# A change to a kernel

A Trainium2 kernel in Tile for eight cores. Each change is traced through the code before it is run; then its result is given, and at the end why.

## The inputs

From the reference program:

~~~python
D_MODEL = 1024
BATCH = 1
SEQ = 1024
DEPTH = 2
MIX_WIDTH = D_MODEL
LRU_WIDTH = MIX_WIDTH // 2
LRU_HEADS = 8
LRU_HEAD_DIM = LRU_WIDTH // LRU_HEADS
LRU_CONV_WIDTH = 4
LRU_C = 8.0
SB_HEADS = 8
SB_HEAD_DIM = (MIX_WIDTH - LRU_WIDTH) // SB_HEADS
SB_WIDTH = SB_HEADS * SB_HEAD_DIM
Q_BLOCK = 128
IN_PROJ_WIDTH = 2 * LRU_WIDTH + 3 * SB_WIDTH
CONF_WIDTH = D_MODEL
CONF_CONV_WIDTH = 31
D_FF = 4 * D_MODEL
RMS_EPS = 1e-6
LN_EPS = 1e-5
N_EVEN = (DEPTH + 1) // 2
N_ODD = DEPTH // 2
kernel_name = "hybrid_rglru_stickbreak_conformer_trunk"
~~~

The reference program's inputs, by name, type and shape, before any split over the cores:

~~~text
x: bfloat16 [1, 1024, 1024]
ev_norm_g: bfloat16 [1, 1024]
ev_w_in: bfloat16 [1, 1024, 2560]
ev_conv_w: bfloat16 [1, 4, 512]
ev_conv_b: bfloat16 [1, 512]
ev_gate_a_w: bfloat16 [1, 8, 64, 64]
ev_gate_a_b: bfloat16 [1, 512]
ev_gate_x_w: bfloat16 [1, 8, 64, 64]
ev_gate_x_b: bfloat16 [1, 512]
ev_lam: bfloat16 [1, 512]
ev_w_out: bfloat16 [1, 1024, 1024]
od_norm_g: bfloat16 [1, 1024]
od_pw1_w: bfloat16 [1, 1024, 2048]
od_pw1_b: bfloat16 [1, 2048]
od_dw_w: bfloat16 [1, 31, 1024]
od_dw_b: bfloat16 [1, 1024]
od_ln_g: bfloat16 [1, 1024]
od_ln_b: bfloat16 [1, 1024]
od_pw2_w: bfloat16 [1, 1024, 1024]
od_pw2_b: bfloat16 [1, 1024]
mlp_norm_g: bfloat16 [2, 1024]
mlp_w1: bfloat16 [2, 1024, 4096]
mlp_w2: bfloat16 [2, 4096, 1024]
final_g: bfloat16 [1024]
~~~

## The kernel

This version passes the check below.

~~~python
from concourse import mybir
import concourse.bass as bass
from concourse.kernels.custom_comms.mesh import tile_mesh_allgather_device, tile_mesh_alltoall_device
A8 = ("core_a", "core_b", "hbm")
RG = [list(range(8))]
AL = mybir.AluOpType
AF = mybir.ActivationFunctionType
AX = mybir.AxisListType
BF = mybir.dt.bfloat16
F32 = mybir.dt.float32
I32 = mybir.dt.int32
NEG = -30000.0
def input_shard_spec():
    return {
        "ev_conv_w": (None, None, A8), "ev_conv_b": (None, A8),
        "ev_gate_a_w": (None, A8, None, None), "ev_gate_x_w": (None, A8, None, None),
        "ev_gate_a_b": (None, A8), "ev_gate_x_b": (None, A8), "ev_lam": (None, A8),
        "od_dw_w": (None, None, A8), "od_dw_b": (None, A8),
        "mlp_w1": (None, None, A8), "mlp_w2": (None, A8, None),
    }
def kernel(tc, ins, outs):
    nc = tc.nc
    out = outs[0]
    V, S, T, G, D = nc.vector, nc.scalar, nc.tensor, nc.gpsimd, nc.sync
    pid = nc.partition_id()
    x = ins["x"][0]
    with tc.sbuf_pool(name="const", bufs=1) as cp, \
            tc.sbuf_pool(name="work", bufs=2) as wp, \
            tc.psum_pool(name="psum", bufs=1) as pp:
        def big(name):
            return pp.tile([128, 512], F32, name=name, tag="big", bufs=5)
        def small(shape, dt, name):
            return pp.tile(shape, dt, name=name, tag="small", bufs=2)
        def ct(shape, dt, name):
            return cp.tile(shape, dt, name=name)
        idb = ct([128, 128], BF, "idb")
        G.memset(idb[:], 0.0)
        G.affine_select(out=idb[:], in_=idb[:], compare_op=AL.not_equal, fill=1.0, base=0, pattern=[[-1, 128]], channel_multiplier=1)
        idf = ct([128, 128], F32, "idf")
        G.memset(idf[:], 0.0)
        G.affine_select(out=idf[:], in_=idf[:], compare_op=AL.not_equal, fill=1.0, base=0, pattern=[[-1, 128]], channel_multiplier=1)
        mhalf = ct([128, 4], F32, "mhalf")
        V.memset(mhalf[:], -0.5)
        ones = ct([128, 128], BF, "ones")
        V.memset(ones[:], 1.0)
        onesf = ct([128, 128], F32, "onesf")
        V.memset(onesf[:], 1.0)
        ones1k = ct([128, 128], BF, "ones1k")
        V.memset(ones1k[:], 1.0 / 1024)
        low = ct([128, 128], BF, "low")
        G.affine_select(out=low[:], in_=ones[:], compare_op=AL.is_gt, fill=0.0, base=0, pattern=[[-1, 128]], channel_multiplier=1)
        mneg = ct([128, 128], BF, "mneg")
        zero = ct([128, 128], BF, "zero")
        V.memset(zero[:], 0.0)
        G.affine_select(out=mneg[:], in_=zero[:], compare_op=AL.is_gt, fill=NEG, base=0, pattern=[[1, 128]], channel_multiplier=-1)
        xt = [wp.tile([128, 4, 1024], BF, name=f"xt{h}", tag="exB", bufs=2) for h in range(2)]
        def load_x(h):
            for j in range(4):
                r0 = 512 * h + 128 * j
                D.dma_start(out=xt[h][:, j, :], in_=x[r0:r0 + 128, :])
        rowg = ct([8, 128], BF, "rowg")
        rows = ct([8, 128], BF, "rows")
        V.memset(rows[:], 0.0)
        rowb = ct([96, 128], BF, "rowb")
        wi = cp.tile([128, 8, 5, 64], BF, name="wi", tag="wi")
        w_in = ins["ev_w_in"][0].rearrange("(k p) f -> p k f", p=128)
        D.dma_start(out=rowg[:], in_=ins["ev_norm_g"][0].rearrange("(k p) -> k p", p=128))
        load_x(0)
        for pos, seg in enumerate((1, 0, 2, 3, 4)):
            (S if pos < 2 else G).dma_start(out=wi[:, :, pos, :], in_=w_in[:, :, bass.ds(pid * 64 + 512 * seg, 64)])
        D.dma_start(out=rows[0:4, 0:64], in_=ins["ev_conv_w"][0])
        D.dma_start(out=rows[4:5, 0:64], in_=ins["ev_conv_b"][:, :])
        D.dma_start(out=rows[5:6, 0:64], in_=ins["ev_gate_a_b"][:, :])
        D.dma_start(out=rows[5:6, 64:128], in_=ins["ev_gate_x_b"][:, :])
        D.dma_start(out=rows[6:7, 0:64], in_=ins["ev_lam"][:, :])
        gw = ct([64, 128], BF, "gw")
        D.dma_start(out=gw[:, 0:64], in_=ins["ev_gate_a_w"][0, 0])
        D.dma_start(out=gw[:, 64:128], in_=ins["ev_gate_x_w"][0, 0])
        load_x(1)
        D.dma_start(out=rowb[0:1, :], in_=ins["od_pw1_b"][:, bass.ds(pid * 128, 128)])
        D.dma_start(out=rowb[1:2, :], in_=ins["od_pw1_b"][:, bass.ds(pid * 128 + 1024, 128)])
        D.dma_start(out=rowb[2:3, :], in_=ins["od_dw_b"][:, :])
        D.dma_start(out=rowb[3:34, :], in_=ins["od_dw_w"][0])
        gr = {"ev": 8}
        r0 = 34
        for nm, ap in (("m0", ins["mlp_norm_g"][0]), ("od", ins["od_norm_g"][0]),
                       ("m1", ins["mlp_norm_g"][1]), ("lg", ins["od_ln_g"][0]), ("lb", ins["od_ln_b"][0]),
                       ("pb", ins["od_pw2_b"][0]), ("fg", ins["final_g"])):
            D.dma_start(out=rowb[r0:r0 + 8, :], in_=ap.rearrange("(k p) -> k p", p=128))
            gr[nm] = 32 + r0
            r0 += 8
        wo = cp.tile([128, 8, 1024], BF, name="wo", tag="wo")
        for q in range(4):
            for hf in range(2):
                D.dma_start(out=wo[64 * hf:64 * hf + 64, 2 * q:2 * q + 2], in_=ins["ev_w_out"][0][512 * hf + 128 * q:512 * hf + 128 * q + 128, :].rearrange("(r p) f -> p r f", p=64))
        pw1 = ct([128, 8, 2, 128], BF, "pw1")
        pw2 = ct([128, 8, 1024], BF, "pw2")
        w1 = [ct([128, 8, 512], BF, "w1_0")]
        w2 = [ct([128, 4, 1024], BF, "w2_0")]
        def load_mlp(l):
            s1 = ins["mlp_w1"][l].rearrange("(k p) f -> p k f", p=128)
            s2 = ins["mlp_w2"][l].rearrange("(k p) f -> p k f", p=128)
            for q in range(4):
                D.dma_start(out=w1[l][:, 2 * q:2 * q + 2], in_=s1[:, 2 * q:2 * q + 2])
            for q in range(4):
                D.dma_start(out=w2[l][:, q:q + 1], in_=s2[:, q:q + 1])
        load_mlp(0)
        pw = ins["od_pw1_w"][0].rearrange("(k p) f -> p k f", p=128)
        for s in range(2):
            D.dma_start(out=pw1[:, :, s, :], in_=pw[:, :, bass.ds(pid * 128 + 1024 * s, 128)])
        p2 = ins["od_pw2_w"][0].rearrange("(k p) f -> p k f", p=128)
        for q in range(8):
            D.dma_start(out=pw2[:, q:q + 1], in_=p2[:, q:q + 1])
        vec = ct([128, 128], F32, "vec")
        warm = ct([1, 1], F32, "warm")
        S.activation(out=warm[:], in_=onesf[0:1, 0:1], func=AF.Square)
        gps = small([128, 8], BF, "gps")
        T.transpose(gps[:], rowg[:], idb[0:8, 0:8])
        V.tensor_copy(vec[:, 8:16], gps[:])
        def vec_early():
            vps = small([128, 8], BF, "vps")
            T.transpose(vps[:], rows[:], idb[0:8, 0:8])
            V.tensor_copy(vec[:, 0:8], vps[:])
        def rsqrt(v, shape, name):
            y = wp.tile(shape, F32, name=name + "y")
            t = wp.tile(shape, F32, name=name + "t")
            V.tensor_scalar(out=t[:].bitcast(I32), in0=v.bitcast(I32), scalar1=1, scalar2=None, op0=AL.logical_shift_right)
            V.tensor_scalar(out=y[:].bitcast(I32), in0=t[:].bitcast(I32), scalar1=-1.0, scalar2=1597463007.0, op0=AL.mult, op1=AL.add)
            for _ in range(2):
                V.tensor_tensor(out=t[:], in0=y[:], in1=y[:], op=AL.mult)
                V.scalar_tensor_tensor(out=t[:], in0=t[:], scalar=-0.5, in1=v, op0=AL.mult, op1=AL.mult)
                V.scalar_tensor_tensor(out=y[:], in0=t[:], scalar=1.5, in1=y[:], op0=AL.add, op1=AL.mult)
            return y
        wtap = ct([128, 32], BF, "wtap")
        V.memset(wtap[:, 31:32], 0.0)
        def vec_late():
            vps2 = small([128, 96], BF, "vps2")
            T.transpose(vps2[:, 0:90], rowb[0:90, :], idb[0:90, 0:90])
            V.tensor_copy(vec[:, 32:122], vps2[:, 0:90])
            V.tensor_scalar(out=bg2[:], in0=vc(33), scalar1=0.5, scalar2=None, op0=AL.mult)
        def vc(i, n=1):
            return vec[:, i:i + n]
        wprep = cp.tile([128, 4608], BF, name="wprep", tag="wprep")
        whi = wprep[:, 0:2560].rearrange("p (k s f) -> p k s f", k=8, s=5)
        wlo = wprep[:, 2560:4608].rearrange("p (k s f) -> p k s f", k=8, s=4)
        def w_hi(p0, p1, act, ks=range(8)):
            for k in ks:
                if act:
                    S.activation(out=whi[:, k, p0:p1], in_=wi[:, k, p0:p1], func=AF.Copy, scale=vc(8 + k))
                else:
                    V.tensor_scalar(out=whi[:, k, p0:p1], in0=wi[:, k, p0:p1], scalar1=vc(8 + k), scalar2=None, op0=AL.mult)
        def w_lo(p0, p1, eng):
            for k in range(8):
                eng.scalar_tensor_tensor(out=wlo[:, k, p0:p1], in0=wi[:, k, p0:p1], scalar=vc(8 + k), in1=whi[:, k, p0:p1], op0=AL.mult, op1=AL.subtract)
        c8 = ct([128, 4], F32, "c8")
        bg2 = ct([128, 1], F32, "bg2")
        def prep_c8():
            S.activation(out=c8[:, 0:1], in_=vc(6), func=AF.Softplus, scale=-1.0)
            V.tensor_scalar(out=c8[:, 1:2], in0=c8[:, 0:1], scalar1=4.0, scalar2=None, op0=AL.mult)
            V.tensor_scalar(out=c8[:, 2:3], in0=c8[:, 0:1], scalar1=-4.0, scalar2=None, op0=AL.mult)
            V.tensor_scalar(out=c8[:, 3:4], in0=vc(5), scalar1=0.5, scalar2=None, op0=AL.mult)
        xr = [ct([128, 8, 64], F32, f"xr{h}") for h in range(2)]
        xT = [wp.tile([128, 8, 512], BF, name=f"xT{h}", tag="exA", bufs=2) for h in range(2)]
        qT = [ct([64, 512], BF, f"qT{h}") for h in range(2)]
        kT = [ct([64, 512], BF, f"kT{h}") for h in range(2)]
        vt = [ct([128, 4, 64], BF, f"vt{h}") for h in range(2)]
        xe = [ct([128, 515], F32, f"xe{h}") for h in range(2)]
        V.memset(xe[0][:, 0:3], 0.0)
        hs = [ct([64, 512], F32, f"hs{h}") for h in range(2)]
        Y = [ct([128, 8, 64], BF, f"Y{h}") for h in range(2)]
        sss = {}
        def tr_x(h, j):
            tp = small([128, 8, 128], BF, "tp")
            for k in range(8):
                T.transpose(tp[:, k, :], xt[h][:, j, k * 128:(k + 1) * 128], idb[:])
            V.tensor_copy(xT[h][:, :, j * 128:(j + 1) * 128], tp[:])
        def stats(h, js=range(4)):
            ss = sss[h] = wp.tile([128, 4], F32, name="ss")
            for j in js:
                junk = wp.tile([128, 1024], BF, name="junk", tag="t2k", bufs=8)
                S.activation(out=junk[:], in_=xt[h][:, j, :], func=AF.Square, accum_out=ss[:, j:j + 1])
        def stats_pe(h, js):
            ss = sss[h]
            gm = small([128, 4, 128], F32, "gm")
            for j in js:
                c = slice(j * 128, (j + 1) * 128)
                for k in range(8):
                    T.matmul(gm[:, j, :], lhsT=xT[h][:, k, c], rhs=xT[h][:, k, c], start=(k == 0), stop=(k == 7))
            for j in js:
                junk = wp.tile([128, 128], F32, name="dgr", bufs=4)
                V.scalar_tensor_tensor(out=junk[:], in0=gm[:, j, :], scalar=1.0, in1=idf[:], op0=AL.mult, op1=AL.mult, accum_out=ss[:, j:j + 1])
        rss, rbs = {}, {}
        def rstd(h):
            ss = sss[h]
            G.tensor_scalar(out=ss[:], in0=ss[:], scalar1=1.0 / 1024, scalar2=1e-6, op0=AL.mult, op1=AL.add)
            rs = rss[h] = wp.tile([128, 4], F32, name="rs")
            G.tensor_tensor(out=rs[:], in0=ss[:], in1=mhalf[:], op=AL.pow)
            dgs4 = []
            for j in range(4):
                dg = wp.tile([128, 128], F32, name="dgr", bufs=4)
                V.tensor_scalar(out=dg[:], in0=idf[:], scalar1=rs[:, j:j + 1], scalar2=None, op0=AL.mult)
                dgs4.append(dg)
            yield
            rp = small([128, 512], F32, "rp")
            for j in range(4):
                T.matmul(rp[:, j * 128:(j + 1) * 128], lhsT=onesf[:], rhs=dgs4[j][:], start=True, stop=True)
            rbs[h] = wp.tile([128, 512], F32, name="rb", tag="rb", bufs=2)
            S.copy(rbs[h][:], rp[:])
        def two(h, name, s0):
            p = big(name)
            for i, w in enumerate((whi, wlo)):
                for k in range(8):
                    T.matmul(p[:], lhsT=w[:, k, s0:s0 + 2, :].rearrange("p a b -> p (a b)"), rhs=xT[h][:, k, :],
                             start=(i == 0 and k == 0), stop=(i == 1 and k == 7))
                yield p
        def proj_pr(h):
            for pr in two(h, "pr", 0):
                yield
            if h == 1:
                V.tensor_copy(xe[1][:, 0:3], xe[0][:, 512:515])
            V.tensor_tensor(out=xe[h][:, 3:515], in0=pr[:], in1=rbs[h][:], op=AL.mult)
        def proj_qkv(h):
            for qk in two(h, "qk", 2):
                yield
            rb = rbs[h]
            V.tensor_tensor(out=qT[h][:], in0=qk[0:64, :], in1=rb[0:64, :], op=AL.mult)
            V.tensor_tensor(out=kT[h][:], in0=qk[64:128, :], in1=rb[64:128, :], op=AL.mult)
            if h == 1:
                yield
            vp = small([128, 4, 64], F32, "vp")
            for j in range(4):
                for k in range(8):
                    T.matmul(vp[:, j, :], lhsT=xT[h][:, k, j * 128:(j + 1) * 128], rhs=whi[:, k, 4, :], start=(k == 0), stop=(k == 7))
            V.tensor_tensor(out=vt[h][:], in0=vp[:], in1=rss[h][:].unsqueeze(2).broadcast_to([128, 4, 64]), op=AL.mult)
            V.tensor_copy(xr[h][:], xT[h][:, :, bass.ds(pid * 64, 64)])
        xcs = {}
        def lru_conv(h):
            xc = xcs[h] = wp.tile([64, 512], F32, name="xcf", tag="t2k", bufs=8)
            V.tensor_scalar(out=xc[:], in0=xe[h][0:64, 0:512], scalar1=vec[0:64, 0:1], scalar2=vec[0:64, 4:5], op0=AL.mult, op1=AL.add)
            for k in range(1, 4):
                if k == 2:
                    yield
                V.scalar_tensor_tensor(out=xc[:], in0=xe[h][0:64, k:k + 512], scalar=vec[0:64, k:k + 1], in1=xc[:], op0=AL.mult, op1=AL.add)
            xb = xbs[h] = wp.tile([64, 512], BF, name="xcb", tag="t1k", bufs=4)
            V.tensor_copy(xb[:], xc[:])
        xbs = {}
        def lru_gate(h):
            gt = gts[h] = pp.tile([128, 512], F32, name="gt", tag="av", bufs=1)
            T.matmul(gt[:], lhsT=gw[:], rhs=xbs[h][:], start=True, stop=True)
        gts = {}
        ges = {}
        def lru_ge(h):
            ge = ges[h] = wp.tile([64, 512], F32, name="ge", tag="t2k", bufs=8)
            S.activation(out=ge[:], in_=xe[h][64:128, 3:515], func=AF.Gelu_apprx_tanh)
        def lru_a(h):
            xc, gt = xcs[h], gts[h]
            tr = wp.tile([64, 512], F32, name="tr", tag="t2k", bufs=8)
            S.activation(out=tr[:], in_=gt[0:64, :], func=AF.Tanh, scale=0.5, bias=c8[0:64, 3:4])
            th = wp.tile([64, 512], F32, name="th", tag="t2k", bufs=8)
            S.activation(out=th[:], in_=tr[:], func=AF.Tanh, scale=c8[0:64, 1:2], bias=c8[0:64, 1:2])
            a = wp.tile([64, 512], F32, name="a", tag="t2k", bufs=8)
            S.activation(out=a[:], in_=tr[:], func=AF.Exp, scale=c8[0:64, 2:3], bias=c8[0:64, 2:3])
            w = wp.tile([64, 512], F32, name="w", tag="t2k", bufs=8)
            V.tensor_tensor(out=w[:], in0=a[:], in1=a[:], op=AL.mult)
            V.scalar_tensor_tensor(out=w[:], in0=w[:], scalar=1.0, in1=th[:], op0=AL.add, op1=AL.mult)
            yield
            ti = wp.tile([64, 512], F32, name="ti", tag="t2k", bufs=8)
            S.activation(out=ti[:], in_=gt[64:128, :], func=AF.Tanh, scale=0.5, bias=c8[64:128, 3:4])
            V.scalar_tensor_tensor(out=ti[:], in0=ti[:], scalar=1.0, in1=xc[:], op0=AL.add, op1=AL.mult)
            yield
            S.activation(out=w[:], in_=w[:], func=AF.Sqrt, scale=0.25)
            V.tensor_tensor(out=w[:], in0=w[:], in1=ti[:], op=AL.mult)
            V.tensor_tensor_scan(out=hs[h][:], data0=a[:], data1=w[:], initial=0.0 if h == 0 else hs[0][:, 511:512], op0=AL.mult, op1=AL.add)
            if h == 1:
                lru_ge(h)
            V.tensor_tensor(out=Y[h][0:64].rearrange("p a b -> p (a b)"), in0=ges[h][:], in1=hs[h][:], op=AL.mult)
        def attn_a(h):
            nb = 4 * h + 4
            st = {}
            run = None
            for b in reversed(range(nb)):
                off = max(0, (b - 4 * h) * 128)
                wd = 512 - off
                z = big("z")
                diag = b >= 4 * h
                T.matmul(z[:, 0:wd], lhsT=kT[b // 4][:, (b % 4) * 128:(b % 4 + 1) * 128], rhs=qT[h][:, off:512], start=True, stop=not diag)
                if diag:
                    T.matmul(z[:, 0:128], lhsT=idb[:], rhs=mneg[:], start=False, stop=True)
                sp = wp.tile([128, 512], BF, name="sp", bufs=8)
                ls = wp.tile([128, 512], BF, name="ls", bufs=8)
                S.activation(out=sp[:, 0:wd], in_=z[:, 0:wd], func=AF.Softplus, scale=0.125)
                S.activation(out=ls[:, 0:wd], in_=z[:, 0:wd], func=AF.Softplus, scale=-0.125)
                st[b] = (off, sp, ls, run)
                sts[h] = st
                if b:
                    if run is None:
                        run = (sp, off)
                    else:
                        rt, ro = run
                        nr = wp.tile([128, 512], BF, name="nr", bufs=7)
                        V.tensor_tensor(out=nr[:, ro - off:wd], in0=sp[:, ro - off:wd], in1=rt[:, 0:512 - ro], op=AL.add)
                        if ro > off:
                            V.tensor_copy(nr[:, 0:ro - off], sp[:, 0:ro - off])
                        run = (nr, off)
                yield
            sts[h] = st
        sts = {}
        def attn_b(h, ahead):
            nb = 4 * h + 4
            st = sts[h]
            av = pp.tile([128, 512], F32, name="av", tag="av", bufs=1)
            ars = {}
            def head(b):
                off, sp, ls, run = st[b]
                wd = 512 - off
                ar = ars[b] = big("ar")
                T.matmul(ar[:, 0:wd], lhsT=idb[:], rhs=ls[:, 0:wd], start=True, stop=False)
                T.matmul(ar[:, 0:wd], lhsT=low[:], rhs=sp[:, 0:wd], start=False, stop=run is None)
                if run is not None:
                    rt, ro = run
                    T.matmul(ar[:, ro - off:wd], lhsT=ones[:], rhs=rt[:, 0:512 - ro], start=False, stop=True)
            for b in range(nb - 1, nb - 1 - ahead, -1):
                head(b)
            yield
            for b in reversed(range(nb)):
                off = st[b][0]
                wd = 512 - off
                wt = wp.tile([128, 512], BF, name="wt", tag="t1k", bufs=4)
                S.activation(out=wt[:, 0:wd], in_=ars.pop(b)[:, 0:wd], func=AF.Exp, scale=-1.0)
                if b >= ahead:
                    head(b - ahead)
                T.matmul(av[64:128, off:512], lhsT=vt[b // 4][:, b % 4, :], rhs=wt[:, 0:wd], start=(b == nb - 1), stop=(b == 0), skip_group_check=True)
                yield
            V.tensor_copy(Y[h][64:128].rearrange("p a b -> p (a b)"), av[64:128, :])
            yield
        yT = {}
        def mix_send(h):
            yT[h] = wp.tile([128, 8, 64], BF, name="yT")
            tile_mesh_alltoall_device(tc, yT[h][:], Y[h][:], replica_groups=RG)
        def mix_out(h):
            o = big("o")
            for m in range(8):
                for r in range(8):
                    T.matmul(o[:, m * 64:(m + 1) * 64], lhsT=wo[:, r, m * 128:(m + 1) * 128], rhs=yT[h][:, r, :], start=(r == 0), stop=(r == 7))
                if m == 3:
                    yield
            V.tensor_tensor(out=xr[h][:].rearrange("p a b -> p (a b)"), in0=xr[h][:].rearrange("p a b -> p (a b)"), in1=o[:], op=AL.add)
        def gb(nm):
            return vec[:, gr[nm]:gr[nm] + 8].unsqueeze(2).broadcast_to([128, 8, 64])
        def sumsq_bcast(h, name):
            sq = wp.tile([128, 8, 64], BF, name="sqs", tag="t1k", bufs=4)
            S.activation(out=sq[:], in_=xr[h][:], func=AF.Square)
            p = small([128, 64], F32, name)
            for m in range(8):
                T.matmul(p[:], lhsT=ones[:], rhs=sq[:, m, :], start=(m == 0), stop=(m == 7))
            return p
        def rstd_bcast(sq, eps, name):
            p = small([128, 64], F32, "ssc")
            for m in range(8):
                T.matmul(p[:], lhsT=ones1k[:], rhs=sq[:, m, :], start=(m == 0), stop=(m == 7))
            v = wp.tile([128, 64], F32, name="rv")
            V.tensor_scalar(out=v[:], in0=p[:], scalar1=eps, scalar2=None, op0=AL.add)
            return rsqrt(v[:], [128, 64], "rq")
        xas, r2s, rcvs = {}, {}, {}
        class Sends:
            def __init__(self, outs_, stream=None):
                self.cm = tc.collective(replica_groups=RG, shared_outs=outs_, sems=len(outs_), stream=stream)
                self.cc = self.cm.__enter__()
                self.n = 0
            def send(self, dst, src, **pat):
                sem = self.cc.sems[self.n]
                self.n += 1
                inc = self.cc.remote_dma_broadcast_einops(dst, src, remote_sem=sem, **pat)
                self.cc.wait_inc(sem, inc, acquire=[dst])
            def close(self):
                self.cm.__exit__(None, None, None)
        def mlp_send(h, l):
            xg = wp.tile([128, 8, 64], BF, name="xg")
            xa = xas[h] = wp.tile([128, 8, 8, 64], BF, name="xa", tag="exA", bufs=2)
            s = Sends([xa[:, 0:4], xa[:, 4:8]])
            for q in range(2):
                c = slice(4 * q, 4 * q + 4)
                V.tensor_tensor(out=xg[:, c], in0=xr[h][:, c], in1=gb("m%d" % l)[:, c], op=AL.mult)
                s.send(xa[:, c], xg[:, c], repeat="R p m f -> S p m R f")
            s.close()
        def mlp_stat(h):
            ssp = sumsq_bcast(h, "ssp")
            r2s[h] = wp.tile([128, 64], F32, name="r2")
            V.tensor_scalar(out=r2s[h][:], in0=ssp[:], scalar1=1.0 / 1024, scalar2=1e-6, op0=AL.mult, op1=AL.add)
            V.reciprocal(r2s[h][:], r2s[h][:])
        def mlp_mm(h, l, split=False):
            xa = xas[h]
            act = wp.tile([128, 4, 512], BF, name="act")
            dve = (h, l) == (0, 0)
            act_busy = [dve] * 3 + [False]
            for mt in range(4):
                p = big("p1")
                for k in range(8):
                    T.matmul(p[:], lhsT=w1[l][:, k, mt * 128:(mt + 1) * 128], rhs=xa[:, k].rearrange("p a b -> p (a b)"), start=(k == 0), stop=(k == 7))
                rl = wp.tile([128, 512], F32, name="rl", tag="t2k", bufs=8)
                if act_busy[mt]:
                    V.tensor_scalar(out=rl[:], in0=p[:], scalar1=0.0, scalar2=None, op0=AL.max)
                else:
                    S.activation(out=rl[:], in_=p[:], func=AF.Relu)
                V.tensor_tensor(out=act[:, mt, :], in0=rl[:], in1=rl[:], op=AL.mult)
                yield
            part = wp.tile([128, 8, 8, 64], BF, name="part", tag="exB", bufs=2)
            rcvs[h] = wp.tile([128, 8, 8, 64], BF, name="rcv", tag="exC", bufs=2)
            ps = {}
            def mm2(m, mts):
                if m not in ps:
                    ps[m] = big("p2")
                for mt in mts:
                    T.matmul(ps[m][:], lhsT=w2[l][:, mt, m * 128:(m + 1) * 128], rhs=act[:, mt, :], start=(mt == 0), stop=(mt == 3))
            mm2(0, range(3))
            mm2(1, range(3))
            for m in range(8):
                mm2(m, (3,) if m < 2 else range(4))
                p = ps.pop(m)
                dst = part[:, m].rearrange("p a b -> p (a b)")
                if m % 2:
                    V.tensor_copy(dst, p[:])
                else:
                    S.copy(dst, p[:])
                if split and m == 3:
                    s = Sends([rcvs[h][:, 0:4], rcvs[h][:, 4:8]])
                if split and m % 4 == 3:
                    s.send(rcvs[h][:, m - 3:m + 1], part[:, m - 3:m + 1], rearrange="R p m S f -> S p m R f")
                yield
            if split:
                s.close()
            else:
                tile_mesh_alltoall_device(tc, rcvs[h][:], part[:], "R p m S f -> S p m R f", replica_groups=RG)
        def mlp_fin(h, l):
            p = big("red")
            for r in range(8):
                T.matmul(p[:], lhsT=idb[:], rhs=rcvs[h][:, :, r, :], start=(r == 0), stop=(r == 7))
            red = wp.tile([128, 8, 64], F32, name="red", tag="t2k", bufs=8)
            V.tensor_tensor(out=red[:], in0=p[:].rearrange("p (a b) -> p a b", a=8), in1=r2s[h][:].unsqueeze(1).broadcast_to([128, 8, 64]), op=AL.mult)
            V.tensor_tensor(out=xr[h][:], in0=xr[h][:], in1=red[:], op=AL.add)
        U = {}
        def make_diags():
            idm = wp.tile([128, 64], BF, name="idm")
            wv = wp.tile([128, 16, 2], F32, name="wv")
            V.memset(wv[:, 15:16, :], 0.0)
            for q in range(2):
                s, o = slice(64 * q, 64 * q + 64), slice(64 - 64 * q, 128 - 64 * q)
                V.tensor_copy(idm[s, :], idb[s, s])
                V.tensor_scalar(out=wv[s, :, q], in0=vec[s, 35:66:2], scalar1=0.5, scalar2=None, op0=AL.mult)
                V.tensor_scalar(out=wv[o, 0:15, q], in0=vec[s, 36:66:2], scalar1=0.5, scalar2=None, op0=AL.mult)
            dgp = U["w"] = cp.tile([128, 2560], BF, name="dgp", tag="wi")[:, 0:2048].rearrange("p (a c i) -> p a c i", a=16, c=2)
            V.tensor_tensor(out=dgp.rearrange("p a c i -> p (a c) i"), in0=wv[:].rearrange("p a c -> p (a c)").unsqueeze(2).broadcast_to([128, 32, 64]),
                            in1=idm[:].unsqueeze(1).broadcast_to([128, 32, 64]), op=AL.mult)
        def make_u():
            Ut = cp.tile([128, 4608], BF, name="U", tag="wprep")
            for h in range(2):
                U[h] = [Ut[:, 1088 * h + 544 * c:1088 * h + 544 * c + 542] for c in range(2)]
                for c in range(2):
                    V.memset(U[h][c][64 - 64 * c:128 - 64 * c, 541:542], 0.0)
                    if h == 0:
                        V.memset(U[h][c][64 * c:64 * c + 64, 0:30], 0.0)
        uns = {}
        ras = {}
        def flat(t):
            return t[:].rearrange("p a b -> p (a b)")
        def conf_send(h):
            hb = wp.tile([128, 8, 64], BF, name="xg")
            V.tensor_tensor(out=hb[:], in0=xr[h][:], in1=gb("od"), op=AL.mult)
            xas[h] = wp.tile([128, 8, 8, 64], BF, name="xa", tag="exA", bufs=2)
            ras[h] = wp.tile([128, 8, 64], F32, name="ra", tag="rb", bufs=2)
            s = Sends([xas[h][:], ras[h][:]])
            s.send(xas[h][:], hb[:], repeat="R p m f -> S p m R f")
            return s
        def conf_stat(h, s):
            sq = wp.tile([128, 8, 64], BF, name="sqs", tag="t1k", bufs=4)
            S.activation(out=sq[:], in_=xr[h][:], func=AF.Square)
            rq = rstd_bcast(sq, 1e-6, "rp")
            s.send(ras[h][:], rq[:], repeat="R p f -> S p R f")
            s.close()
        def conf_mm(h):
            xa, ra = xas[h], ras[h]
            pg, pa = big("pg"), big("pa")
            for s, p in ((1, pg), (0, pa)):
                for k in range(8):
                    T.matmul(p[:], lhsT=pw1[:, k, s, :], rhs=xa[:, k].rearrange("p a b -> p (a b)"), start=(k == 0), stop=(k == 7))
                if s:
                    yield
            tg = wp.tile([128, 512], F32, name="ctg", tag="t2k", bufs=8)
            V.tensor_tensor(out=tg[:], in0=pg[:], in1=flat(ra), op=AL.mult)
            S.activation(out=tg[:], in_=tg[:], func=AF.Tanh, scale=0.5, bias=bg2[:])
            yield
            V.tensor_scalar(out=tg[:], in0=tg[:], scalar1=1.0, scalar2=None, op0=AL.add)
            ua = wp.tile([128, 512], F32, name="cua", tag="t2k", bufs=8)
            V.tensor_tensor(out=ua[:], in0=pa[:], in1=flat(ra), op=AL.mult)
            for c in range(2):
                s, o = slice(64 * c, 64 * c + 64), slice(64 - 64 * c, 128 - 64 * c)
                if h == 1:
                    V.tensor_copy(U[1][c][s, 0:30], U[0][c][s, 512:542])
                V.scalar_tensor_tensor(out=U[h][c][s, 30:542], in0=ua[s, :], scalar=vec[s, 32:33], in1=tg[s, :], op0=AL.add, op1=AL.mult)
                if c:
                    V.tensor_copy(U[h][c][o, 0:541], U[h][c][s, 1:542])
                else:
                    S.copy(U[h][c][o, 0:541], U[h][c][s, 1:542])
            yield
            p = big("cc")
            for a in range(16):
                for c in range(2):
                    T.matmul(p[64 * c:64 * c + 64, :], lhsT=U["w"][:, a, c, :], rhs=U[h][c][:, 2 * a:2 * a + 512], start=(a == 0), stop=(a == 15), skip_group_check=True)
                if a % 4 == 3 and a < 15:
                    yield
            uc = wp.tile([128, 8, 64], BF, name="uc")
            S.activation(out=flat(uc), in_=p[:], func=AF.Identity, bias=vc(34))
            uns[h] = wp.tile([128, 8, 64], BF, name="un")
            tile_mesh_alltoall_device(tc, uns[h][:], uc[:], replica_groups=RG, stream="cv")
        def conf_fin(h):
            un = uns[h]
            V.tensor_tensor(out=xr[h][:], in0=xr[h][:], in1=gb("pb"), op=AL.add)
            mp = small([128, 64], F32, "mp")
            for m in range(8):
                T.matmul(mp[:], lhsT=ones1k[:], rhs=un[:, m, :], start=(m == 0), stop=(m == 7))
            xc = wp.tile([128, 8, 64], F32, name="xc2", tag="t2k", bufs=8)
            V.tensor_tensor(out=xc[:], in0=un[:], in1=mp[:].unsqueeze(1).broadcast_to([128, 8, 64]), op=AL.subtract)
            sq = wp.tile([128, 8, 64], BF, name="sqs", tag="t1k", bufs=4)
            S.activation(out=sq[:], in_=xc[:], func=AF.Square)
            yield
            rq = rstd_bcast(sq, 1e-5, "rp")
            y = wp.tile([128, 8, 64], BF, name="y2", tag="t1k", bufs=4)
            for q in range(2):
                V.tensor_tensor(out=xc[:, 4 * q:4 * q + 4], in0=xc[:, 4 * q:4 * q + 4], in1=rq[:].unsqueeze(1).broadcast_to([128, 4, 64]), op=AL.mult)
                for m in range(4 * q, 4 * q + 4):
                    S.activation(out=y[:, m, :], in_=xc[:, m, :], func=AF.Silu, scale=vc(gr["lg"] + m), bias=vc(gr["lb"] + m))
            yield
            o = big("o")
            for r in range(8):
                for m in range(8):
                    T.matmul(o[:, m * 64:(m + 1) * 64], lhsT=pw2[:, r, m * 128:(m + 1) * 128], rhs=y[:, r, :], start=(r == 0 and m == 0), stop=(r == 7), skip_group_check=True)
            V.tensor_tensor(out=flat(xr[h]), in0=flat(xr[h]), in1=o[:], op=AL.add)
            yield
        def fin_q(h, q):
            c = slice(4 * q, 4 * q + 4)
            p = big("red")
            for r in range(8):
                T.matmul(p[:, 0:256], lhsT=idb[:], rhs=rcvs[h][:, c, r, :], start=(r == 0), stop=(r == 7))
            red = wp.tile([128, 4, 64], F32, name="redq", tag="t2k", bufs=8)
            V.tensor_tensor(out=red[:], in0=p[:, 0:256].rearrange("p (a b) -> p a b", a=4), in1=r2s[h][:].unsqueeze(1).broadcast_to([128, 4, 64]), op=AL.mult)
            V.tensor_tensor(out=xr[h][:, c], in0=xr[h][:, c], in1=red[:], op=AL.add)
            sq = wp.tile([128, 4, 64], BF, name="sqq", tag="t1k", bufs=4)
            S.activation(out=sq[:], in_=xr[h][:, c], func=AF.Square)
            hb = wp.tile([128, 4, 64], BF, name="hbq", tag="t1k", bufs=4)
            V.tensor_tensor(out=hb[:], in0=xr[h][:, c], in1=gb("fg")[:, c], op=AL.mult)
            yield sq
            fp = small([128, 2, 128], BF, "fp")
            for m in range(4):
                o = 64 * (m // 2)
                T.transpose(fp[o:o + 64, m % 2, :], hb[:, m, :], idb[:])
            yield fp
        def fin_r(sqs):
            p = big("ssf")
            for o in (0, 64):
                for i in range(8):
                    T.matmul(p[o:o + 64, 0:1], lhsT=sqs[i // 4][:, i % 4, :], rhs=ones1k[:, 0:1], start=(i == 0), stop=(i == 7))
            v = wp.tile([128, 1], F32, name="rvf")
            V.tensor_scalar(out=v[:], in0=p[:, 0:1], scalar1=1e-6, scalar2=None, op0=AL.add)
            G.tensor_tensor(out=v[:], in0=v[:], in1=mhalf[:, 0:1], op=AL.pow)
            return v
        def fin_out(h, fps, v):
            fa = wp.tile([128, 2, 8, 256], BF, name="faq", tag="exC", bufs=2)
            fos = []
            for q in range(2):
                fo = wp.tile([128, 256], BF, name="foq", tag="t1k", bufs=4)
                if q:
                    S.activation(out=fo[:], in_=fps[q][:].rearrange("p a b -> p (a b)"), func=AF.Copy, scale=v[:])
                else:
                    V.tensor_scalar(out=fo[:], in0=fps[q][:].rearrange("p a b -> p (a b)"), scalar1=v[:], scalar2=None, op0=AL.mult)
                fos.append(fo)
            s = Sends([fa[:, 0], fa[:, 1]])
            for q in range(2):
                s.send(fa[:, q], fos[q][:], repeat="R p f -> S p R f")
            s.close()
            for q in range(2):
                for o in range(2):
                    (D if o else S).dma_start(out=out[0][512 * h:512 * h + 512, 512 * q + 256 * o:512 * q + 256 * o + 256].rearrange("(r p) f -> p r f", p=64), in_=fa[64 * o:64 * o + 64, q])
        def final(h):
            sq = wp.tile([128, 8, 64], BF, name="sqs", tag="t1k", bufs=4)
            S.activation(out=sq[:], in_=xr[h][:], func=AF.Square)
            rp = rstd_bcast(sq, 1e-6, "rp")
            xg = wp.tile([128, 8, 64], F32, name="xgf", tag="t2k", bufs=8)
            V.tensor_tensor(out=xg[:], in0=xr[h][:], in1=gb("fg"), op=AL.mult)
            hb = wp.tile([128, 8, 64], BF, name="xg", tag="t1k", bufs=4)
            V.tensor_tensor(out=hb[:], in0=xg[:], in1=rp[:].unsqueeze(1).broadcast_to([128, 8, 64]), op=AL.mult)
            yield
            fo = wp.tile([128, 512], BF, name="fo", tag="t1k", bufs=4)
            fp = small([128, 4, 128], BF, "fp")
            for m in range(8):
                q = 64 * (m // 4)
                T.transpose(fp[q:q + 64, m % 4, :], hb[:, m, :], idb[:])
            V.tensor_copy(fo[:], fp[:].rearrange("p a b -> p (a b)"))
            fa = wp.tile([128, 8, 512], BF, name="fa", tag="exA", bufs=2)
            tile_mesh_allgather_device(tc, fa[:], fo[:], "R p f -> S p R f", replica_groups=RG)
            yield
            for q in range(2):
                G.dma_start(out=out[0][512 * h:512 * h + 512, 512 * q:512 * q + 512].rearrange("(r p) f -> p r f", p=64), in_=fa[64 * q:64 * q + 64])
        def run(g, n=100):
            for _ in range(n):
                if next(g, run) is run:
                    return
        def mix2(a, b, na, nb):
            while True:
                for _ in range(na):
                    if next(a, run) is run:
                        return
                run(b, nb)
        E = mybir.EngineType
        with tc.manual_schedule(engines={E.Activation, E.DVE, E.PE, E.Pool}):
            stats(0)
            tr_x(0, 0)
            tr_x(0, 1)
            w_hi(0, 2, False)
            tr_x(0, 2)
            w_hi(2, 4, True)
            tr_x(0, 3)
            rs0 = rstd(0)
            next(rs0)
            w_lo(0, 2, V)
            w_lo(2, 4, V)
            pr = proj_pr(0)
            next(pr)
            run(rs0)
            w_hi(4, 5, True)
            run(pr)
            lru_ge(0)
            vec_early()
            stats(1, (0, 1))
            qkv = proj_qkv(0)
            next(qkv)
            run(lru_conv(0))
            run(qkv)
            lru_gate(0)
            prep_c8()
            aa = attn_a(0)
            run(aa, 2)
            tr_x(1, 0)
            run(aa)
            tr_x(1, 1)
            tr_x(1, 2)
            tr_x(1, 3)
            ab = attn_b(0, 4)
            next(ab)
            stats_pe(1, (2, 3))
            la0 = lru_a(0)
            next(la0)
            rs1 = rstd(1)
            next(rs1)
            qkv = proj_qkv(1)
            next(qkv)
            run(ab, 4)
            next(la0)
            run(ab)
            run(la0)
            mix_send(0)
            run(rs1)
            next(qkv)
            next(qkv)
            vec_late()
            pr = proj_pr(1)
            next(pr)
            make_diags()
            aa = attn_a(1)
            run(aa, 4)
            run(mix_out(0))
            mlp_send(0, 0)
            run(aa, 2)
            run(pr)
            lc = lru_conv(1)
            run(lc)
            run(aa)
            run(qkv)
            make_u()
            mlp_stat(0)
            ab = attn_b(1, 4)
            mm = mlp_mm(0, 0)
            next(ab)
            lru_gate(1)
            la1 = lru_a(1)
            next(la1)
            run(mm, 1)
            run(ab, 3)
            next(la1)
            run(mm, 1)
            run(ab, 3)
            run(mm, 1)
            run(ab)
            run(la1)
            mix_send(1)
            run(mm, 1)
            run(mm, 1)
            run(mix_out(1))
            mlp_send(1, 0)
            S.activation(out=warm[:], in_=onesf[0:1, 0:1], func=AF.Silu)
            run(mm, 4)
            mlp_stat(1)
            run(mm)
            wl1 = cp.tile([128, 8192], BF, name="wl1", tag="wo")
            w1.append(wl1[:, 0:4096].rearrange("p (k f) -> p k f", k=8))
            w2.append(wl1[:, 4096:8192].rearrange("p (k f) -> p k f", k=4))
            load_mlp(1)
            mm = mlp_mm(1, 0)
            run(mm, 3)
            mlp_fin(0, 0)
            cs = conf_send(0)
            run(mm, 1)
            conf_stat(0, cs)
            run(mm)
            c0 = conf_mm(0)
            run(c0, 3)
            mlp_fin(1, 0)
            cs = conf_send(1)
            run(c0, 2)
            conf_stat(1, cs)
            run(c0)
            c1 = conf_mm(1)
            f0 = conf_fin(0)
            run(c1, 1)
            run(f0, 1)
            run(c1, 2)
            run(f0, 1)
            run(c1, 3)
            run(f0)
            mlp_send(0, 1)
            run(c1)
            mlp_stat(0)
            mm = mlp_mm(0, 1)
            f1 = conf_fin(1)
            run(mm, 1)
            run(f1, 1)
            run(mm, 3)
            run(f1, 1)
            run(mm, 2)
            run(f1)
            mlp_send(1, 1)
            run(mm, 2)
            mlp_stat(1)
            run(mm)
            mm = mlp_mm(1, 1, True)
            run(mm, 2)
            mlp_fin(0, 1)
            run(mm, 2)
            fg = final(0)
            next(fg)
            run(mm, 1)
            next(fg)
            run(mm)
            run(fg)
            q0, q1 = fin_q(1, 0), fin_q(1, 1)
            s0 = next(q0)
            fp0 = next(q0)
            s1 = next(q1)
            v = fin_r((s0, s1))
            fp1 = next(q1)
            fin_out(1, (fp0, fp1), v)
~~~

## The check

Each version is built for the chip and then run in the instruction-level simulator with its race detector on. The run must end, and the outputs must be finite and agree with the reference within bounds. A version can fail by a data race, a semaphore race, a deadlock, NaN or inf, wrong values, a read of memory that it has not written, or a refusal by the build. The simulator fills memory that was never written with NaN and refuses most reads of bytes that still belong to an earlier tile. Tile gives a tile its slot at its first write; tiles of one tag take their slots in the order in which the code first writes them, while other ready work may be reordered; a deadlock over slots is found when the kernel is built.

## Change 1, to the kernel above

~~~diff
--- before.py
+++ after.py
@@ -392,11 +392,13 @@
             xa = xas[h]
             act = wp.tile([128, 4, 512], BF, name="act")
             dve = (h, l) == (0, 0)
-            act_busy = [dve] * 3 + [False]
+            act_busy = [dve] * 2 + [False] * 2
             for mt in range(4):
                 p = big("p1")
                 for k in range(8):
                     T.matmul(p[:], lhsT=w1[l][:, k, mt * 128:(mt + 1) * 128], rhs=xa[:, k].rearrange("p a b -> p (a b)"), start=(k == 0), stop=(k == 7))
+                if dve:
+                    yield
                 rl = wp.tile([128, 512], F32, name="rl", tag="t2k", bufs=8)
                 if act_busy[mt]:
                     V.tensor_scalar(out=rl[:], in0=p[:], scalar1=0.0, scalar2=None, op0=AL.max)
@@ -677,21 +679,25 @@
             run(qkv)
             make_u()
             mlp_stat(0)
+            mm = mlp_mm(0, 0)
+            run(mm, 1)
+            lru_gate(1)
             ab = attn_b(1, 4)
-            mm = mlp_mm(0, 0)
             next(ab)
-            lru_gate(1)
+            run(mm, 1)
+            run(mm, 1)
             la1 = lru_a(1)
             next(la1)
-            run(mm, 1)
             run(ab, 3)
             next(la1)
-            run(mm, 1)
-            run(ab, 3)
+            run(ab, 2)
             run(mm, 1)
             run(ab)
+            run(mm, 1)
             run(la1)
             mix_send(1)
+            run(mm, 2)
+            run(mm, 1)
             run(mm, 1)
             run(mm, 1)
             run(mix_out(1))
~~~

### Trace

1. The hunks in order.
- `act_busy = [dve] * 2 + [False] * 2`: for (0,0) the relu of mt 2 moves from DVE to ScalarE. It touches `rl` (tag t2k, 8 slots) and `p1` (tag big, 5 banks).
- `if dve: yield`: a new stop between the eight `p1` matmuls and the relu, for (0,0) only.
- Schedule: `mlp_mm(0, 0)` and `lru_gate(1)` move ahead of `attn_b(1, 4)`. The trips of `mm`, `ab` and `la1` are regrouped, with two extra run calls after `mix_send(1)`. This touches tags big, av, t1k and t2k.

2. Trip count of `mm` for (0,0). Each mt now yields twice.
- The first run does the mt0 matmuls. The pair after `next(ab)` does relu0, then the mt1 matmuls.
- The run after `run(ab, 2)` does relu1. The run after `run(ab)` does the mt2 matmuls.
- After `mix_send(1)`, `run(mm, 2)` does relu2 and the mt3 matmuls; the next run does relu3.
- The two kept runs give m=0 and m=1. Then `run(mm, 4)` gives m=2..5, and the last `run(mm)` gives m=6, 7 and the all-to-all.

Every `act[:, mt]` is written before `mm2` reads it, including `act[:, 3]`, and nothing is skipped. For the calls (1,0), (0,1) and (1,1), `dve` is False, so their counts stand.

3. Can the five big banks lock? PE runs in written order.
- p1(0) takes one bank. `next(ab)` runs head(7), (6), (5), (4), which makes five.
- The mt1 matmuls need a bank: only p1(0) can free, through relu0. That is written on DVE before the mt1 matmuls, with only `make_u`, the `r2` work and older operations ahead of it. It depends on p1(0) alone, so the bank comes free.
- Live set now: ar7, ar6, ar5, ar4, p1(1).

4. Middle trips, `run(ab, 3)`: head(3) needs a bank while p1(1) stays unread.
- `S.activation(out=wt[:, 0:wd], in_=ars.pop(b)...` for b=7 frees ar7. On ScalarE it follows tr, th and a, which need only `gt`, `c8` and each other; `gt` was issued on PE ahead of the heads.
- So head(3) takes ar7's bank, head(2) takes ar6's and head(1) takes ar5's.

In `run(ab, 2)`, head(0) takes ar4's bank after Exp(4), and b=3 adds no head. The live set is then p1(1), ar2, ar1, ar0, and relu1 frees p1(1). The later p1(2) and p1(3) meet free banks. No cycle arises in this tag.

5. Tag av has one bank, shared by `gt` and `av`. Does `av` written early wait for a read that sits behind it?
- First writes in order: `gt` in `lru_gate(1)`, then `av` at b=7. The tile() call of `av` is later still than `gt`, and the slot goes at first write anyway.
- The b=7 matmul into `av[64:128, 384:512]` waits for the last read of `gt`, the `ti` Tanh in the second `next(la1)`. ScalarE order is Exp7, Exp6, Exp5, ti.
- Exp6 and Exp5 read ar6 and ar5, made in `next(ab)` ahead of the blocked PE matmul. Their `wt` tiles use three of four t1k slots. The earlier holders `xcb` and `sqs` were last read by `lru_gate(1)` and `mlp_stat(0)`, both earlier on PE.
- So ti runs, `gt` is released and av(7) proceeds.

Exp4 takes the fourth t1k slot. Exp3 waits for av(7) to free a `wt`, which needs only ti, already ahead on ScalarE. That closes the wait chain.

6. Tag t2k: live around `ti` are xcf, tr, th, a, w, ti, at most seven with rl0, and rl0 is released by the DVE multiply written before `w`. rl1 comes after tr and th have had their last reads. `ge` follows with a, w and ti. Eight slots cover this.

7. PSUM accumulation and bank conflicts. Each p1, ar, av and p2 group has its own bank. The Trainium skill's PSUM page says a `first_mm` clears the bits of its bank over the written quadrants; no other group is open there. In `av`, b=7 starts the group and later b overwrite clear columns and add on set ones, as the loop is unchanged. Handing the bank from `gt` to `av` is ordered by the tile release.

8. Relu of mt2 on ScalarE: it reads fp32 PSUM and writes fp32 SBUF, both legal. Its place is after `run(la1)` on ScalarE, where Sqrt waits for DVE's w; DVE waits there on av(0), issued earlier on PE, on the scan's inputs and on `ge`. The Y copy from `av` comes before `run(la1)` writes Y's other half, and `mix_send(1)` follows both.

9. Collectives keep their order: `mix_send(1)`, `mlp_send(1, 0)`, then the `part` exchange. The mt0 matmuls read `xa`, whose sends are written earlier in `mlp_send(0, 0)`. `part` at m=1 before `mix_out(1)` adds no new holder, since `p2` is copied out at once.

10. Weighing: no fault found. The riskiest access is the `av` write waiting on `gt` while p1(1) occupies a big bank; it closes with the `ti` activation behind only Exp7 to Exp5, whose inputs are already on PE's done side. The forecast is a pass, with the residual risk in slot cycles.

Verdict before the run: it passes the check (chance of passing: 88 in 100).

### Result

The version passed the check.

## Why change 1 passed

A near version deadlocked:

~~~text
concourse.bass_interp.DeadlockException: Deadlock detected!
Tile wl1_1144 (needed by I-1145, InstDMACopy from kernel.py::104) is waiting for a slot of tag 'wo' of pool 'const' (bufs=1); all of that tag's slots are held by wo_176.
Tile av_876 (needed by I-919, InstMatmult from kernel.py::332) is waiting for a slot of tag 'av' (without tag= or offset=, a tile's tag is its name) of pool 'psum' (bufs=1); all of that tag's slots are held by gt_874.
Tile wt_941 (needed by I-942, InstActivation from kernel.py::329) is waiting for a slot of tag 't1k' of pool 'work' (bufs=4); all of that tag's slots are held by wt_913, wt_920, wt_927, wt_934.
[cut]
~~~

From that version to this one:

~~~diff
--- before.py
+++ after.py
@@ -689,6 +689,7 @@
             la1 = lru_a(1)
             next(la1)
-            run(ab, 5)
+            run(ab, 3)
             next(la1)
+            run(ab, 2)
             run(mm, 1)
             run(ab)
~~~

The tightest place is the one-bank tag `av`, which `gt` and `av` share. The `b == 7` matmul into `av[64:128, off:512]` cannot be placed until `gt` has had its last read, the `ti` Tanh on `gt[64:128, :]` in the second `next(la1)`.

In this version `run(ab, 3)` puts only the Exps of b = 7, 6 and 5 ahead of that Tanh on ScalarE. They fill three of the four `t1k` slots, and none of them waits for an `av` matmul. So `ti` runs, `gt` is released, `av` gets its slot, and in `run(ab, 2)` the Exp of b = 4 takes the fourth slot, while that of b = 3 takes one that an `av` matmul has freed.

The near version has `run(ab, 5)` there. The Exps of b = 7 to 4 take the four slots, likely `wt_913`, `wt_920`, `wt_927` and `wt_934`. The fifth, `wt_941`, needs one freed by an `av` matmul. `av_876` waits for `gt_874`, and the Tanh that would release it stands behind the fifth Exp on ScalarE.

The `wl1_1144` line is likely a consequence: `wo_176` is still held because the later `mix_out` matmuls never ran. The rule, that a slot frees only after its holder's last reader and that ScalarE keeps its written order under `tc.manual_schedule`, comes from the code and the message.

The trace in hindsight. The forecast was right, for the right cause. Step 5 decided it: `gt` before `av`, Exp7 to Exp5 ahead of `ti`, and Exp3 as the first Exp that waits for av(7). The near message confirms that count: four `wt` tiles held and a fifth waiting.

No step that carries the verdict proved false. Step 3's claim that only p1(0) can free a bank is too strong: Exp7 on ScalarE waits for no mt1 matmul and could free ar7 as well, so the bank comes free either way. The recounts agree: `mm` does the mt1 matmuls on its third trip and reaches m = 1 before `mix_out(1)`; the big tag is full at p1(0) plus four heads; heads 3 to 0 come with b = 7 to 4; t2k stays within the seven that step 6 allows around `ti`, and in fact below it, since `w` is first written only after `rl0` has had its last read on DVE.

The pass settles the residual doubt over slot cycles for the build. It settles nothing about a chip, where nothing was run.

To carry over. When generator trips are regrouped around a one-slot tag, count how many activations stand ahead of the holder's last reader on the same in-order engine, and check that their own tag has that many slots without needing the blocked matmul.
